# A change to a kernel

A Trainium2 kernel in Tile for eight cores. Each change is traced through the code before it is run; then its result is given, and at the end why.

## The inputs

From the reference program:

~~~python
D_MODEL = 1024
BATCH = 1
SEQ = 2048
DEPTH = 1
N_MIXERS = 4
MIXER_WIDTH = D_MODEL // 4
D_MIX = N_MIXERS * MIXER_WIDTH
SGU_HEADS = 4
SGU_CHUNK = 128
S5_GROUP = 16
S5_GROUPS = MIXER_WIDTH // S5_GROUP
S5_STATE = 64
S5_DT_MIN = 1e-3
S5_DT_MAX = 1e-1
LRU_HEADS = 4
LRU_CONV = 4
LRU_C = 8.0
FOX_HEADS = 4
FOX_HEAD_DIM = MIXER_WIDTH // FOX_HEADS
ATTN_BLOCK = 128
D_FF = 4 * D_MODEL
RMS_EPS = 1e-6
D_IN_PROJ = 8 * MIXER_WIDTH + FOX_HEADS
kernel_name = "hybrid_parallel_heads_sgu_s5_rglru_fox"
_first_inputs = setup_float32
_narrow_inputs = setup_float32
~~~

The reference program's inputs, by name, type and shape, before any split over the cores:

~~~text
x: bfloat16 [1, 2048, 1024]
norm1_g: bfloat16 [1, 1024]
w_in: bfloat16 [1, 1024, 2052]
sgu_norm_g: bfloat16 [1, 256]
sgu_w: bfloat16 [1, 4, 128, 128]
sgu_b: bfloat16 [1, 4, 128]
s5_lambda_re: bfloat16 [1, 16, 64]
s5_lambda_im: bfloat16 [1, 16, 64]
s5_log_dt: bfloat16 [1, 16]
s5_b_re: bfloat16 [1, 16, 64, 16]
s5_b_im: bfloat16 [1, 16, 64, 16]
s5_c_re: bfloat16 [1, 16, 16, 64]
s5_c_im: bfloat16 [1, 16, 16, 64]
s5_d: bfloat16 [1, 256]
s5_glu_w: bfloat16 [1, 256, 256]
s5_glu_b: bfloat16 [1, 256]
lru_conv_w: bfloat16 [1, 4, 256]
lru_conv_b: bfloat16 [1, 256]
lru_wa: bfloat16 [1, 4, 64, 64]
lru_ba: bfloat16 [1, 4, 64]
lru_wx: bfloat16 [1, 4, 64, 64]
lru_bx: bfloat16 [1, 4, 64]
lru_lambda: bfloat16 [1, 256]
fox_fgate_b: bfloat16 [1, 4]
mix_norm_g: bfloat16 [1, 1024]
w_out: bfloat16 [1, 1024, 1024]
norm2_g: bfloat16 [1, 1024]
w_mlp_in: bfloat16 [1, 1024, 4096]
w_mlp_out: bfloat16 [1, 4096, 1024]
final_g: bfloat16 [1024]
~~~

## The kernel

This version passes the check below. Parts that the changes do not touch are left out, as marked.

~~~python
import numpy as np
import ml_dtypes
import concourse.bass as bass
from concourse import mybir
BF = mybir.dt.bfloat16
F32 = mybir.dt.float32
AF = mybir.ActivationFunctionType
ALU = mybir.AluOpType
AX = mybir.AxisListType
EIGHT = ("core_a", "core_b", "hbm")
G8 = [list(range(8))]
EPS = 1e-6
NEG = -1.0e30
TWO_PI = 6.2831850
ONE2 = float(np.uint32(0x3F803F80).view(np.float32))
# ... lines 16 to 27 left out
def _tables():
    bf = ml_dtypes.bfloat16
    ident = np.eye(128, dtype=np.float32).astype(bf)
# ... lines 31 to 43 left out
    grid = np.concatenate([np.arange(17), 16 * np.arange(128)]).astype(np.float32)
    grid = np.broadcast_to(grid, (128, 145)).copy()
    return ident, onehot, masks.astype(bf), grid
def kernel(tc, ins, outs):
    nc = tc.nc
    V, S, T, P, SY = nc.vector, nc.scalar, nc.tensor, nc.gpsimd, nc.sync
# ... lines 50 to 56 left out
    with es:
# ... lines 58 to 60 left out
        sb = mixs.enter_context(tc.sbuf_pool(name="mix", bufs=1))
# ... lines 62 to 66 left out
        def mm(shape, dt=F32, name="mm"):
            return psM.tile(shape, dt, name=name, tag="mm")
        def sm(shape, dt=F32, name="sm"):
            return psS.tile(shape, dt, name=name, tag="sm")
# ... lines 71 to 74 left out
        def po_(shape, dt=F32, name="po"):
            return psO.tile(shape, dt, name=name, tag="po")
# ... lines 77 to 92 left out
        xt = pers.tile([128, 2, 1024], BF, name="xt")
        xin = ins["x"][0].rearrange("(b p) d -> b p d", p=128)
        for b in range(2):
            SY.dma_start(xt[:, b, :], xin[b])
        ident = pers.tile([128, 128], BF, name="ident")
        S.dma_start(ident[:], ident_d[:])
        grow = sb.tile([8, 128], BF, name="grow")
        S.dma_start(grow[:], flat(ins["norm1_g"][:]).rearrange("(r f) -> r f", f=128))
        lre = sb.tile([128, 1], BF, name="lre")
        lim = sb.tile([128, 1], BF, name="lim")
        ldt = sb.tile([128, 1], BF, name="ldt")
        for g in range(2):
            SY.dma_start(ldt[64 * g:64 * g + 64, :], ins["s5_log_dt"][0:1, g:g + 1].broadcast_to([64, 1]))
        SY.dma_start(lim[:], flat(ins["s5_lambda_im"][:]).unsqueeze(1))
        SY.dma_start(lre[:], flat(ins["s5_lambda_re"][:]).unsqueeze(1))
        grid = sb.tile([128, 145], F32, name="grid")
        SY.dma_start(grid[:], grid_d[:])
        w_in = ins["w_in"][0].rearrange("(k p) n -> p k n", p=128)
        win = winp.tile([128, 8, 2052], BF, name="win")
        for k4 in range(2):
            paced(win[:, 4 * k4:4 * k4 + 4, 1536:2052], w_in[:, 4 * k4:4 * k4 + 4, 1536:2052])
        bfb = sb.tile([128, 4], BF, name="bfb")
        SY.dma_start(bfb[:], ins["fox_fgate_b"][0:1, :].broadcast_to([128, 4]))
        lamc = sb.tile([128, 2], BF, name="lamc")
        for t in range(2):
            SY.dma_start(lamc[:, t:t + 1], ins["lru_lambda"][0, 128 * t:128 * t + 128].unsqueeze(1))
        paced(win[:, :, 1280:1536], w_in[:, :, 1280:1536], depth=2)
        braw = sb.tile([128, 2, 16], BF, name="braw")
        craw = sb.tile([32, 2, 2, 64], BF, name="craw")
# ... lines 122 to 124 left out
        for j, n in enumerate(("s5_c_re", "s5_c_im")):
            SY.dma_start(craw[:, j], ins[n][0].rearrange("g h p -> (g h) p").unsqueeze(1).broadcast_to([32, 2, 64]))
        SY.dma_start(drow[:], flat(ins["s5_d"][:]).unsqueeze(1))
        paced(win[:, :, 768:1024], w_in[:, :, 768:1024], depth=2)
        pid = SY.partition_id()
        oneh = pers.tile([128, 24], F32, name="oneh")
        SY.dma_start(oneh[:], onehot_d[bass.ds(pid, 1), :].broadcast_to([128, 24]))
        for lo, hi in ((512, 768), (1024, 1280), (0, 256), (256, 512)):
            paced(win[:, :, lo:hi], w_in[:, :, lo:hi], depth=2)
# ... lines 134 to 140 left out
        CW, CB, BA, BX, LAM, MG, N2, SGB = 0, 8, 10, 12, 14, 16, 24, 32
        masks = sb.tile([128, 512], BF, name="masks")
        SY.dma_start(masks[:], masks_d[bass.ds(pid, 1), :, :].rearrange("o p f -> (o p) f"))
        wg = sb.tile([128, 2, 2, 128], BF, name="wg")
        P.memset(wg[:], 0.0)
        for j, n in enumerate(("lru_wa", "lru_wx")):
            for hh in range(2):
                SY.dma_start(wg[64 * hh:64 * hh + 64, j, :, 64 * hh:64 * hh + 64],
# ... lines 149 to 152 left out
        SY.dma_start(sgg[:], ins["sgu_norm_g"][0:1, :].broadcast_to([128, 256]))
# ... lines 154 to 157 left out
        onec = pers.tile([128, 1], F32, name="onec")
        V.memset(onec[:], 1.0)
# ... lines 160 to 162 left out
        V.memset(onesb[:], 1.0)
        onesf = sb.tile([128, 128], F32, name="onesf")
        V.memset(onesf[:], 1.0)
        triu = sb.tile([128, 128], F32, name="triu")
        P.affine_select(triu[:], onesf[:], [[1, 128]], ALU.is_ge, 0.0, base=0, channel_multiplier=-1)
# ... lines 168 to 184 stand in the diff
        P.memset(gt[:], 0.0)
        P.memset(ca[:], 0.0)
        P.memset(wst[:], 0.0)
        bbb = sb.tile([128, 2, 32], BF, name="bbb")
        P.memset(bbb[:], 0.0)
        junk = pers.tile([128, 1024], BF, name="junk")
        junk2 = sb.tile([128, 256], BF, name="junk2")
        hx = sb.tile([128, 2, 1024], BF, name="hx", tag="hx")
        def rstd(ssn, n, name):
            r = sb.tile([128, n], F32, name=name + "_r")
            V.tensor_scalar(r[:], ssn, EPS, None, ALU.add)
            P.tensor_tensor(r[:], r[:], mhalf[:, 0:n], ALU.pow)
            return r
        def f32copy(src, shape, name):
            t = sb.tile(shape, F32, name=name)
            V.tensor_copy(t[:], src)
            return t
        ss1 = sb.tile([128, 2], F32, name="ss1")
# ... lines 203 to 239 stand in the diff
                for k in range(4):
                    kk = half * 4 + k
                    T.transpose(pt[:, k, :], hx[:, b, kk * 128:kk * 128 + 128], ident[:])
                if b == 0:
                    g = g1[:, half * 4:half * 4 + 4].unsqueeze(2).broadcast_to([128, 4, 128])
                    V.tensor_tensor(hT[:, half * 4:half * 4 + 4, b * 128:b * 128 + 128], pt[:], g, ALU.mult)
                else:
# ... lines 247 to 274 stand in the diff
        def proj(lo):
            pk = mm([128, 256], name="pk")
            for k in range(8):
                T.matmul(pk[:], lhsT=win[:, k, lo:lo + 128], rhs=hT[:, k, :], start=k == 0, stop=k == 7)
            return pk
        def do_k(t):
            pk = proj(1536 + 128 * t)
            for hh in range(2):
# ... lines 283 to 294 stand in the diff
                src = pq[64 * hh:64 * hh + 64, :].rearrange("p (b f) -> p b f", b=2)
                if hh == 0:
# ... lines 297 to 308 stand in the diff
        T.matmul(pcum[:, 0, :], lhsT=triu[:], rhs=fsp[:, 0, :], start=True, stop=True)
        T.matmul(pcum[:, 1, :], lhsT=onesf[:], rhs=fsp[:, 0, :], start=True, stop=False)
        T.matmul(pcum[:, 1, :], lhsT=triu[:], rhs=fsp[:, 1, :], start=False, stop=True)
        fcum = sb.tile([128, 3, 4], F32, name="fcum")
        V.tensor_copy(fcum[:], pcum[:])
        fall = sb.tile([128, 8, 4], F32, name="fall")
# ... lines 315 to 321 stand in the diff
        V.tensor_tensor(fac[:, 2:3], ai[:, 1:2], limf[:], ALU.mult)
        V.scalar_tensor_tensor(fac[:, 0:1], nre[:], lref[:], fac[:, 2:3], ALU.mult, ALU.add)
        V.tensor_tensor(fac[:, 3:4], nre[:], limf[:], ALU.mult)
        V.scalar_tensor_tensor(fac[:, 1:2], ai[:, 1:2], lref[:], fac[:, 3:4], ALU.mult, ALU.subtract)
        V.tensor_scalar(fac[:, 0:2], fac[:, 0:2], den[:], None, ALU.mult)
        bb = sb.tile([128, 2, 16], F32, name="bb")
# ... lines 328 to 330 left out
        V.scalar_tensor_tensor(bb[:, 0, :], braw[:, 0, :], fac[:, 0:1], btmp[:, 0, :], ALU.mult, ALU.subtract)
        V.scalar_tensor_tensor(bb[:, 1, :], braw[:, 1, :], fac[:, 0:1], btmp[:, 1, :], ALU.mult, ALU.add)
        def halves():
            for g in range(2):
                yield slice(64 * g, 64 * g + 64), slice(16 * g, 16 * g + 16)
        def cmul(dst, base, n, negate_im, E, tname):
            t = [sb.tile([128, 17, 16], F32, name="cm%d" % j, tag=tname[j]) for j in range(4)]
            arb = ar[:, 0:n].unsqueeze(2).broadcast_to([128, n, 16])
            aib = ai[:, 0:n].unsqueeze(2).broadcast_to([128, n, 16])
            bre = base[:, 0, :].unsqueeze(1).broadcast_to([128, n, 16])
            bim = base[:, 1, :].unsqueeze(1).broadcast_to([128, n, 16])
            E.tensor_tensor(t[0][:, 0:n, :], arb, bre, ALU.mult)
            E.tensor_tensor(t[1][:, 0:n, :], aib, bim, ALU.mult)
            E.tensor_tensor(t[2][:, 0:n, :], arb, bim, ALU.mult)
            E.tensor_tensor(t[3][:, 0:n, :], aib, bre, ALU.mult)
            for pp, cs in halves():
                E.tensor_tensor(dst[pp, 0, 0:n, cs], t[0][pp, 0:n, :], t[1][pp, 0:n, :], ALU.subtract)
                if negate_im:
                    V.scalar_tensor_tensor(dst[pp, 1, 0:n, cs], t[2][pp, 0:n, :], -1.0, t[3][pp, 0:n, :], ALU.mult, ALU.subtract)
# ... lines 350 to 365 stand in the diff
        V.tensor_reduce(foff[:], fmask[:].rearrange("p r h -> p h r"), AX.X, ALU.add)
        ncc = sb.tile([128, 2, 4], F32, name="ncc")
        V.tensor_tensor(ncc[:], fcum[:, 0:2, :], foff[:].unsqueeze(1).broadcast_to([128, 2, 4]), ALU.add)
        c3 = sb.tile([128, 2, 2, 4, 3], BF, name="c3")
        rem1 = sb.tile([128, 2, 4], F32, name="rem1")
        rem2 = sb.tile([128, 2, 4], F32, name="rem2")
        def dup(t):
            return t[:].unsqueeze(2).broadcast_to([128, 2, 2, 4])
# ... lines 374 to 378 left out
        pc3 = po_([24, 2, 128], BF, name="pc3")
        for b in range(2):
            T.transpose(pc3[:, b, :], c3[:, b].rearrange("p a h j -> p (a h j)"), ident[:])
        src_c = sb.tile([24, 256], BF, name="src_c")
        V.tensor_copy(src_c[:], pc3[:].rearrange("p b f -> p (b f)"))
        with tc.collective(replica_groups=G8, shared_outs=[kaug[:], qaug[:], vaug[:]], sems=1, stream="qkv") as cc:
            inc = 0
            inc += cc.remote_dma_broadcast_einops(kaug[0:64], src_k[:].rearrange("p a h f -> p (a h) f"), remote_sem=cc.sems[0], rearrange="R p S f -> S p R f")
            inc += cc.remote_dma_broadcast_einops(vaug[:, :, :, 0:64], src_v[:].rearrange("p a h b c -> p (a h) b c"), remote_sem=cc.sems[0], rearrange="R p S b c -> S p R b c")
# ... lines 388 to 403 stand in the diff
        src_u = sb.tile([32, 8, 256], BF, name="src_u")
        for t in range(2):
            pu = proj(512 + 128 * t)
            for s_ in range(4):
                if s_ % 2 == 0:
                    V.tensor_copy(src_u[:, 4 * t + s_, :], pu[32 * s_:32 * s_ + 32, :])
                else:
                    S.copy(src_u[:, 4 * t + s_, :], pu[32 * s_:32 * s_ + 32, :])
        with tc.collective(replica_groups=G8, shared_outs=[ust[:]], sems=1, stream="u") as cc:
            inc = 0
            for q in range(4):
                inc += cc.remote_dma_broadcast_einops(ust[32 * q:32 * q + 32, q:q + 2048], src_u[:], remote_sem=cc.sems[0], rearrange="R a S f -> S a (R f)")
            cc.wait_inc(cc.sems[0], inc, acquire=[ust[:]])
        pv = po_([128, NV], BF, name="pv")
# ... lines 418 to 424 stand in the diff
            for m in range(4):
                T.transpose(pw[:, m, :], wst[:, c, 12 - 4 * m:16 - 4 * m, :].rearrange("p a b -> p (a b)"), ident[:])
            S.copy(wT[:, c], pw[:])
        drf = f32copy(drow[:], [32, 1], "drf")
        ddiag = sb.tile([32, 32], BF, name="ddiag")
        V.tensor_scalar(ddiag[:], ident[0:32, 0:32], drf[:], None, ALU.mult)
        pg = sm([32, 16, 32], name="pg")
# ... lines 432 to 437 stand in the diff
        hb = sb.tile([128, 4], F32, name="hb")
        V.tensor_scalar(hb[:], vt[:, BA:BA + 4], 0.5, None, ALU.mult)
        cdiag = sb.tile([128, 4, 2, 128], BF, name="cdiag")
        for k in range(4):
            for t in range(2):
                P.tensor_scalar(cdiag[:, k, t, :], ident[:], vt[:, CW + 2 * k + t:CW + 1 + 2 * k + t], 0.0, ALU.mult, ALU.add)
        kf = kaug[:].rearrange("p r f -> p (r f)")
        src_o = sb.tile([128, 8, 64], BF, name="src_o")
        gate = []
        def s_chunk(i, c0):
# ... lines 448 to 451 left out
            T.matmul(ps[:, 0:cw], lhsT=qaug[0:67, i, :], rhs=kf[0:67, c0:c0 + cw], start=True, stop=not last)
            if last:
                T.matmul(ps[:, cw - 256:cw], lhsT=ident[:], rhs=masks[:, 0:256], start=False, stop=True)
            gate.append(V.tensor_reduce(mx[:, i, c0 // 512:c0 // 512 + 1], ps[:, 0:cw], AX.X, ALU.max, negate=True))
        chunks = [(i, c0) for i in range(8) for c0 in range(0, (2 * i + 2) * 128, 512)]
        s_next = iter(chunks)
        def s_steps(n):
            for _ in range(n):
                s_chunk(*next(s_next))
        def attn_shift(i0, n):
            nm = sb.tile([128, n], F32, name="nm%d" % i0)
            V.tensor_reduce(nm[:], mx[:, i0:i0 + n, :], AX.X, ALU.min)
# ... lines 464 to 467 left out
        def attn_shift2(i0, n, mh):
            pm = sm([2, n, 128], BF, name="pm")
            for j in range(n):
                T.transpose(pm[:, j, :], mh[:, j, :], ident[:])
            V.tensor_copy(qaug[96:98, i0:i0 + n, :], pm[:])
        pTs = {}
        def p_st(i, c0):
# ... lines 475 to 479 left out
            for j in range(c0, c0 + cn):
                last = j >= nk - 2
                o = ps[:, (j - c0) * 128:(j - c0) * 128 + 128]
                T.matmul(o, lhsT=kf[0:98, j * 128:j * 128 + 128], rhs=qaug[0:98, i, :], start=True, stop=not last)
                if last:
                    mc = 256 + 128 * (j - nk + 2)
                    T.matmul(o, lhsT=ident[:], rhs=masks[:, mc:mc + 128], start=False, stop=True)
            S.activation(pTs[i][:, c0:c0 + cn, :], ps[:, 0:cn * 128].rearrange("p (j f) -> p j f", f=128), AF.Exp)
# ... lines 488 to 491 left out
        def attn_p(i0, n, fillers=()):
            po = po_([128, 4, 65], name="po")
# ... lines 494 to 509 left out
            V.reciprocal(rs[:], po[:, 0:n, 64])
            V.tensor_tensor(src_o[:, i0:i0 + n, :], po[:, 0:n, 0:64], rs[:].unsqueeze(2).broadcast_to([128, n, 64]), ALU.mult)
        ynT = pers.tile([128, 8, 256], BF, name="ynT")
        gg = sb.tile([128, 2, 256], BF, name="gg")
        ga = sb.tile([128, 2, 512], BF, name="ga")
        def do_gate(t):
            pc = proj(1024 + 128 * t)
            S.activation(gg[:, t, :], pc[:], AF.Gelu_apprx_tanh)
        def do_a(b):
            pa = mm([128, 512], name="pa")
            for k in range(8):
                T.matmul(pa[:], lhsT=hT[:, k, 128 * b:128 * b + 128], rhs=win[:, k, 0:512], start=k == 0, stop=k == 7)
                if k in (3, 7):
                    s_steps(1)
            S.activation(ga[:, b, :], pa[:], AF.Gelu_apprx_tanh)
        def load_weights():
            w_out = ins["w_out"][0].rearrange("(k p) n -> p k n", p=128)
            for k2 in range(4):
                paced(wo[:, 2 * k2:2 * k2 + 2, :], w_out[:, 2 * k2:2 * k2 + 2, :], depth=2, after=gate[0] if k2 == 0 else None)
            for cg in range(16):
                lo = 256 * (cg % 8)
# ... lines 531 to 549 stand in the diff
            for m in range(4):
                T.matmul(pvs[:, c, :], lhsT=wT[:, c, m, :], rhs=ust[:, 4 * m + 3:4 * m + 3 + 16 * 127 + 1:16], start=m == 0, stop=m == 3)
# ... lines 552 to 559 stand in the diff
        V.tensor_tensor(t5[:], vv[:], sinB, ALU.mult)
        V.tensor_tensor(rt[:, 0, :], rt[:, 0, :], t5[:, 1, :], ALU.add)
        V.tensor_tensor(rt[:, 1, :], rt[:, 1, :], t5[:, 0, :], ALU.subtract)
        rs5 = sb.tile([128, 2, 128], F32, name="rs5", tag="ca2")
        for c in range(2):
            V.tensor_tensor_scan(rs5[:, c, :], rho[:], rt[:, c, :], 0.0, ALU.mult, ALU.add)
        V.tensor_tensor(rt[:], rs5[:], cosB, ALU.mult)
# ... lines 567 to 588 stand in the diff
            T.matmul(pY[:, 4 * m:16, :], lhsT=l, rhs=gt[:, 0:16 - 4 * m, :], start=m == 0, stop=False)
        for c in range(2):
            T.matmul(pY[:], lhsT=s5s[:, c, 0:128], rhs=ca[:, c, 1:17, :], start=False, stop=c == 1)
        ysrc = sb.tile([128, 512], BF, name="ysrc")
        S.activation(ysrc[:], pY[:].rearrange("p i c -> p (i c)"), AF.Gelu_apprx_tanh)
        yrec = sb.tile([128, 2, 8, 32], BF, name="yrec")
        with tc.collective(replica_groups=G8, shared_outs=[yrec[:]], sems=1, stream="yb") as cc:
            inc = 0
            for b in range(2):
# ... lines 598 to 616 stand in the diff
        S.activation(sq[:], tau[:], AF.Sqrt, scale=0.25)
        for t in range(2):
            S.activation(la[:, t, :], tr_[:, t, :], AF.Exp, bias=sp2[:, 2 + t:3 + t], scale=sp2[:, 2 + t:3 + t])
        trt = sb.tile([128, 2], F32, name="trt")
# ... lines 621 to 634 stand in the diff
                V.tensor_copy(lsum[:, 1, t:t + 1], lh[:, t, 255:256])
        lall = sb.tile([128, 8, 4], F32, name="lall")
        def lru_send():
            with tc.collective(replica_groups=G8, shared_outs=[lall[:]], sems=1, stream="lru") as cc:
                inc = cc.remote_dma_broadcast_einops(lall[:], lsum[:].rearrange("p a b -> p (a b)"), remote_sem=cc.sems[0], repeat="R p f -> S p R f")
# ... lines 640 to 648 left out
        one = lambda: s_steps(1)
        attn_p(0, 4, [one, lru_b, one, lru_scan, one, lru_send])
        s_steps(20 - len(gate))
        mh6 = attn_shift(6, 2)
        psg = sm([128, 4, 128], BF, name="psg")
        for h in range(4):
            T.transpose(psg[:, h, :], sgw[:, h, :], ident[:])
        sgT = sb.tile([128, 4, 128], BF, name="sgT")
        S.copy(sgT[:], psg[:])
# ... lines 658 to 664 stand in the diff
        ya = sb.tile([128, 2, 256], BF, name="ya")
        def sgu_v():
            for b in range(2):
                V.scalar_tensor_tensor(vn[:, :, b, :], ga[:, b, 256:512].rearrange("p (h c) -> p h c", h=4), rv[:, b:b + 1],
                                       sgg[:].rearrange("p (h c) -> p h c", h=4), ALU.mult, ALU.mult)
        def sgu_mix():
            px = mm([128, 4, 2, 64], name="px")
            for h in range(4):
                T.matmul(px[:, h], lhsT=sgT[:, h, :], rhs=vn[:, h, :, :], start=True, stop=True)
            for h in range(4):
                V.scalar_tensor_tensor(ya[:, :, 64 * h:64 * h + 64], px[:, h], vt[:, SGB + h:SGB + 1 + h], ga[:, :, 64 * h:64 * h + 64], ALU.add, ALU.mult)
        gst = {}
# ... lines 677 to 683 stand in the diff
            yb = sb.tile([128, 2, 256], BF, name=name + "_yb", tag="g_yb")
            for b in range(2):
                V.tensor_scalar(yb[:, b, :], y[:, b, :], r[:, b:b + 1], amp, ALU.mult, ALU.mult)
            pt = sm([128, 2, 2, 128], BF, name=name + "_pt")
            for b in range(2):
                for t in range(2):
                    T.transpose(pt[:, t, b, :], yb[:, b, 128 * t:128 * t + 128], ident[:])
            for t in range(2):
                g = vt[:, MG + cblk + t:MG + 1 + cblk + t]
# ... lines 693 to 699 left out
        yc = sb.tile([128, 2, 256], F32, name="yc", tag="L0")
        ycb = sb.tile([128, 2, 256], BF, name="ycb")
        s2 = sb.tile([128, 2, 256], BF, name="s2")
        ssc = sb.tile([128, 2], F32, name="ssc")
        rcb = sb.tile([128, 2, 2], BF, name="rcb")
        def lru_fin():
            for t in range(2):
                V.tensor_tensor_scan(lend[:, t, :], lall[:, :, t], lall[:, :, 2 + t], 0.0, ALU.mult, ALU.add)
            for t in range(2):
# ... lines 709 to 723 stand in the diff
            V.tensor_tensor(rcb[:, 1, :], rc[:], rcb[:, 0, :], ALU.subtract)
            pR = sm([128, 256], name="pR")
            for b in range(2):
                for j in range(2):
                    T.matmul(pR[:, 128 * b:128 * b + 128], lhsT=rcb[:, j, b:b + 1].broadcast_to([128, 128]), rhs=ident[:], start=j == 0, stop=j == 1)
            for t in range(2):
                V.scalar_tensor_tensor(ynT[:, 4 + t, :], ycb[:, t, :], vt[:, MG + 4 + t:MG + 5 + t], pR[:], ALU.mult, ALU.mult)
        yrf = yrec[:].rearrange("p b r c -> p b (r c)")
        ybT = sb.tile([128, 2, 2, 128], BF, name="ybT")
        yg = sb.tile([128, 2, 256], F32, name="yg", tag="tau")
        tg = sb.tile([128, 2, 256], F32, name="tg", tag="ix")
        def glu1():
            pyt = sm([128, 2, 2, 128], BF, name="pyt")
# ... lines 737 to 743 stand in the diff
                for t in range(2):
                    T.matmul(pgl[:, b, :], lhsT=ybT[:, b, t, :], rhs=glw[:, t, :], start=t == 0, stop=False)
                T.matmul(pgl[:, b, :], lhsT=onesb[0:1, :], rhs=glb[:], start=False, stop=True)
            S.activation(tg[:], pgl[:], AF.Tanh, scale=0.5)
        def glu3():
            V.scalar_tensor_tensor(yg[:], tg[:], 1.0, yrf, ALU.add, ALU.mult)
# ... lines 750 to 756 left out
        group_out(yg, 2, "gb_", amp=0.5, perm=True)
        x2f = pers.tile([128, 2, 1024], F32, name="x2f")
        x2b = sb.tile([128, 2, 1024], BF, name="x2b", tag="hx")
        h2T = pers.tile([128, 8, 256], BF, name="h2T")
        pws = {}
        for b in range(2):
            for n in range(2):
                pw = (st if b == 0 else pt_)([128, 512], name="pwo")
                cs = slice(512 * n, 512 * n + 512)
                T.matmul(pw[:], lhsT=ident[:], rhs=xt[:, b, cs], start=True, stop=False)
                for k in (0, 1, 4, 5, 2, 3):
                    T.matmul(pw[:], lhsT=ynT[:, k, 128 * b:128 * b + 128], rhs=wo[:, k, cs], start=False, stop=False)
                pws[b, n] = pw
        ssd = sb.tile([128, 2], F32, name="ssd")
        S.activation(junk[:, 0:256], yd[:, 0, :], AF.Square, scale=1.0 / 16, accum_out=ssd[:, 0:1])
        V.scalar_tensor_tensor(junk2[:], yd[:, 1, :], 1.0 / 256, yd[:, 1, :], ALU.mult, ALU.mult, accum_out=ssd[:, 1:2])
        rd = rstd(ssd[:], 2, "rd")
        pdt = sm([128, 2, 2, 128], BF, name="pdt")
# ... lines 775 to 777 left out
        for b in range(2):
            for t in range(2):
                T.transpose(pdt[:, b, t, :], ydn[:, b, 128 * t:128 * t + 128], ident[:])
            for t in range(2):
                g = vt[:, MG + 6 + t:MG + 7 + t]
# ... lines 783 to 786 left out
        for b in range(2):
            for n in range(2):
                pw = pws[b, n]
                cs = slice(512 * n, 512 * n + 512)
                for k in range(6, 8):
                    T.matmul(pw[:], lhsT=ynT[:, k, 128 * b:128 * b + 128], rhs=wo[:, k, cs], start=False, stop=k == 7)
                if n == 0:
                    V.tensor_copy(x2b[:, b, cs], pw[:])
                else:
                    S.copy(x2b[:, b, cs], pw[:])
        for b in range(2):
            for n in range(2):
                pt = (mm if n == 0 else po_)([128, 4, 128], BF, name="pt2")
                for k in range(4):
                    kk = n * 4 + k
                    T.transpose(pt[:, k, :], x2b[:, b, kk * 128:kk * 128 + 128], ident[:])
                if n == 0:
                    g = vt[:, N2 + n * 4:N2 + n * 4 + 4].unsqueeze(2).broadcast_to([128, 4, 128])
                    V.tensor_tensor(h2T[:, n * 4:n * 4 + 4, b * 128:b * 128 + 128], pt[:], g, ALU.mult)
                else:
                    for k in range(4):
                        kk = n * 4 + k
                        S.mul(h2T[:, kk, b * 128:b * 128 + 128], pt[:, k, :], vt[:, N2 + kk:N2 + kk + 1])
# ... lines 810 to 819 left out
        sb = late
        ss2 = sb.tile([128, 2], F32, name="ss2")
        for b in range(2):
            S.activation(junk[:], x2f[:, b, :], AF.Square, scale=1.0 / 32, accum_out=ss2[:, b:b + 1])
        rsq = sb.tile([128, 2], F32, name="rsq")
        V.tensor_scalar(rsq[:], ss2[:], EPS, None, ALU.add)
        V.reciprocal(rsq[:], rsq[:])
# ... lines 827 to 829 left out
        for m in range(32):
            ph = mm([128, 256], name="ph")
# ... lines 832 to 840 left out
        for b in range(2):
# ... lines 842 to 844 left out
            for n in range(2):
                cs = slice(512 * n, 512 * n + 512)
                pm0 = st([128, 512], name="pm0")
                for m in range(32):
                    T.matmul(pm0[:], lhsT=hid[:, m, 128 * b:128 * b + 128], rhs=w2t[m][:, cs], start=m == 0, stop=m == 31)
                V.scalar_tensor_tensor(x3[:, cs], pm0[:], rsq[:, b:b + 1], x2f[:, b, cs], ALU.mult, ALU.add)
                S.activation(junk[:, 0:512], x3[:, cs], AF.Square, scale=1.0 / 32, accum_out=ss3[:, n:n + 1])
                if n == 0:
                    V.tensor_scalar(ss3[:, 0:1], ss3[:, 0:1], EPS, None, ALU.add)
                    V.tensor_tensor(x3[:, cs], x3[:, cs], fgb[:, cs], ALU.mult)
            r3 = sb.tile([128, 1], F32, name="r3%d" % b)
            V.tensor_tensor(r3[:], ss3[:, 0:1], ss3[:, 1:2], ALU.add)
            P.tensor_tensor(r3[:], r3[:], mhalf[:, 0:1], ALU.pow)
# ... lines 858 to 864 left out
~~~

## The check

Each version is built for the chip and then run in the instruction-level simulator with its race detector on. The run must end, and the outputs must be finite and agree with the reference within bounds. A version can fail by a data race, a semaphore race, a deadlock, NaN or inf, wrong values, a read of memory that it has not written, or a refusal by the build. The simulator fills memory that was never written with NaN and refuses most reads of bytes that still belong to an earlier tile. Tile gives a tile its slot at its first write; tiles of one tag take their slots in the order in which the code first writes them, while other ready work may be reordered; a deadlock over slots is found when the kernel is built. The race detector takes semaphore waits and drains, with what follows from them, as order. Queue order serves between TensorE's matmuls and transposes, except in the row-tile case below; on another engine it does not order a compute instruction's write after an earlier compute instruction's read, whatever the distance. It also counts as data races, when nothing orders them, two engines on one PSUM bank and 32-partition quadrant, reads included; two matmuls from different row tiles of one tiling mode into one bank and quadrant; and two Pool instructions in which different Q7 cores both read or both write the same 16 partitions, the cores being counted from each operand's start partition. A wait on an engine's compute instruction covers its earlier compute instructions. Most reads of SBUF or PSUM bytes last written under another tensor's name are refused, padding included.

## Change 1, to the kernel above

~~~diff
--- before.py
+++ after.py
@@ -168,17 +168,10 @@
         kaug = sb.tile([98, 8, 256], BF, name="kaug")
         qaug = sb.tile([98, 8, 128], BF, name="qaug")
         vaug = sb.tile([128, 8, 2, 80], BF, name="vaug")
-        V.memset(kaug[64:96, :, :].rearrange("p r f -> p (r f)").bitcast(F32), 0.0)
-        V.memset(kaug[96:98, :, :].rearrange("p r f -> p (r f)").bitcast(F32), ONE2)
-        V.memset(qaug[64:96, :, :].rearrange("p r f -> p (r f)").bitcast(F32), 0.0)
-        V.memset(qaug[64:67, :, :].rearrange("p r f -> p (r f)").bitcast(F32), ONE2)
+        ust = sb.tile([128, 2052], BF, name="ust")
+        mx = sb.tile([128, 8, 4], F32, name="mx")
+        s5s = sb.tile([128, 2, 130], BF, name="s5s")
         P.memset(vaug[:, :, :, 64:65], 1.0)
-        ust = sb.tile([128, 2052], BF, name="ust")
-        V.memset(ust[:, 0:4], 0.0)
-        mx = sb.tile([128, 8, 4], F32, name="mx")
-        V.memset(mx[:], 3.0e38)
-        s5s = sb.tile([128, 2, 130], BF, name="s5s")
-        V.memset(s5s[:, :, 0:1], 0.0)
         gt = sb.tile([128, 16, 32], BF, name="gt")
         ca = sb.tile([128, 2, 17, 32], BF, name="ca")
         wst = sb.tile([128, 2, 16, 32], BF, name="wst")
@@ -203,37 +196,28 @@
         V.scalar_tensor_tensor(hx[:, 1, :], xt[:, 0, :], 1.0 / 1024, xt[:, 0, :], ALU.mult, ALU.mult, accum_out=ss1[:, 0:1])
         S.activation(junk[:], xt[:, 1, :], AF.Square, scale=1.0 / 32, accum_out=ss1[:, 1:2])
         r1 = [rstd(ss1[:, b:b + 1], 1, "n1%d" % b) for b in range(2)]
+        limf = f32copy(lim[:], [128, 1], "limf")
+        dtt = sb.tile([128, 1], F32, name="dtt")
+        S.activation(dtt[:], ldt[:], AF.Exp)
         pg1 = sm([128, 8], BF, name="pg1")
         T.transpose(pg1[:], grow[:], ident[0:8, 0:8])
         g1 = sb.tile([128, 8], F32, name="g1")
         V.tensor_copy(g1[:], pg1[:])
-        lref = f32copy(lre[:], [128, 1], "lref")
-        limf = f32copy(lim[:], [128, 1], "limf")
-        dtt = sb.tile([128, 1], F32, name="dtt")
-        S.activation(dtt[:], ldt[:], AF.Exp)
-        den = sb.tile([128, 1], F32, name="den")
-        V.tensor_tensor(den[:], lref[:], lref[:], ALU.mult)
-        V.scalar_tensor_tensor(den[:], limf[:], limf[:], den[:], ALU.mult, ALU.add)
-        V.reciprocal(den[:], den[:])
         thp = sb.tile([128, 1], F32, name="thp")
         V.tensor_scalar(thp[:], limf[:], dtt[:], 1.0 / (2.0 * np.pi), ALU.mult, ALU.mult)
-        xdt = sb.tile([128, 1], F32, name="xdt")
-        V.tensor_tensor(xdt[:], lref[:], dtt[:], ALU.mult)
-        magt = sb.tile([128, 17], F32, name="magt")
-        S.activation(magt[:], grid[:, 0:17], AF.Exp, scale=xdt[:])
         tph = sb.tile([128, 2, 145], F32, name="tph")
         V.tensor_scalar(tph[:, 0, :], grid[:], thp[:], None, ALU.mult)
         V.tensor_scalar(tph[:, 1, :], grid[:], thp[:], 0.25, ALU.mult, ALU.add)
+        V.tensor_scalar(hx[:, 0, :], xt[:, 0, :], r1[0][:], None, ALU.mult)
         rnd = sb.tile([128, 2, 145], F32, name="rnd")
         MAGIC = 12582912.0
         V.tensor_scalar(rnd[:], tph[:], MAGIC, None, ALU.add)
         V.tensor_scalar(rnd[:], rnd[:], MAGIC, None, ALU.subtract)
+        V.tensor_scalar(hx[:, 1, :], xt[:, 1, :], r1[1][:], None, ALU.mult)
         V.tensor_tensor(tph[:], tph[:], rnd[:], ALU.subtract)
         sc = sb.tile([128, 2, 145], F32, name="sc")
         S.activation(sc[:], tph[:], AF.Sin, scale=TWO_PI)
         hT = sb.tile([128, 8, 256], BF, name="hT")
-        for b in range(2):
-            V.tensor_scalar(hx[:, b, :], xt[:, b, :], r1[b][:], None, ALU.mult)
         for b in range(2):
             for half in range(2):
                 pt = (st if half == 0 else pt_)([128, 4, 128], BF, name="pt")
@@ -247,28 +231,31 @@
                     for k in range(4):
                         kk = half * 4 + k
                         S.mul(hT[:, kk, 128:256], pt[:, k, :], g1[:, kk:kk + 1])
-        fyl = sb.tile([128, 10], F32, name="fyl")
-        V.tensor_copy(fyl[:, 8:10], lamc[:])
-        pf = po_([128, 2, 4], name="pf")
-        for b in range(2):
-            for k in range(8):
-                T.matmul(pf[:, b, :], lhsT=hT[:, k, 128 * b:128 * b + 128], rhs=win[:, k, 2048:2052], start=k == 0, stop=k == 7)
-        fy = fyl[:, 0:8].rearrange("p (b h) -> p b h", b=2)
-        V.tensor_tensor(fy, pf[:], bfb[:].unsqueeze(1).broadcast_to([128, 2, 4]), ALU.add)
-        fa = sb.tile([128, 10], F32, name="fa")
-        V.scalar_tensor_tensor(fa[:], fyl[:], -1.0, fyl[:], ALU.mult, ALU.max)
-        fe = sb.tile([128, 10], F32, name="fe")
-        S.activation(fe[:], fa[:], AF.Exp, scale=-1.0)
-        fl = sb.tile([128, 10], F32, name="fl")
-        S.activation(fl[:], fe[:], AF.Ln, bias=onec[:])
-        fm = sb.tile([128, 10], F32, name="fm")
-        V.tensor_scalar(fm[:], fyl[:], -1.0, 0.0, ALU.mult, ALU.max)
+        lref = f32copy(lre[:], [128, 1], "lref")
+        xdt = sb.tile([128, 1], F32, name="xdt")
+        V.tensor_tensor(xdt[:], lref[:], dtt[:], ALU.mult)
+        magt = sb.tile([128, 17], F32, name="magt")
+        S.activation(magt[:], grid[:, 0:17], AF.Exp, scale=xdt[:])
+        den = sb.tile([128, 1], F32, name="den")
+        V.tensor_tensor(den[:], lref[:], lref[:], ALU.mult)
+        V.scalar_tensor_tensor(den[:], limf[:], limf[:], den[:], ALU.mult, ALU.add)
+        V.reciprocal(den[:], den[:])
         ar = sb.tile([128, 17], F32, name="ar")
         ai = sb.tile([128, 17], F32, name="ai")
         V.tensor_tensor(ar[:], magt[:], sc[:, 1, 0:17], ALU.mult)
         V.tensor_tensor(ai[:], magt[:], sc[:, 0, 0:17], ALU.mult)
         sinT = sc[:, 0, 17:145]
         cosT = sc[:, 1, 17:145]
+        fyl = sb.tile([128, 10], F32, name="fyl")
+        V.tensor_copy(fyl[:, 8:10], lamc[:])
+        fy = fyl[:, 0:8].rearrange("p (b h) -> p b h", b=2)
+        V.memset(kaug[64:96, :, :].rearrange("p r f -> p (r f)").bitcast(F32), 0.0)
+        V.memset(kaug[96:98, :, :].rearrange("p r f -> p (r f)").bitcast(F32), ONE2)
+        V.memset(qaug[64:96, :, :].rearrange("p r f -> p (r f)").bitcast(F32), 0.0)
+        V.memset(qaug[64:67, :, :].rearrange("p r f -> p (r f)").bitcast(F32), ONE2)
+        V.memset(ust[:, 0:4], 0.0)
+        V.memset(mx[:], 3.0e38)
+        V.memset(s5s[:, :, 0:1], 0.0)
         src_k = sb.tile([64, 2, 4, 256], BF, name="src_k")
         src_q = sb.tile([64, 2, 4, 128], BF, name="src_q")
         src_v = sb.tile([128, 2, 4, 2, 64], BF, name="src_v")
@@ -283,12 +270,13 @@
                 V.tensor_copy(src_k[:, 0, 2 * t + hh, :], pk[64 * hh:64 * hh + 64, :])
                 S.copy(src_k[:, 1, 2 * t + hh, :], pk[64 * hh:64 * hh + 64, :])
         def do_v(b):
-            pvv = mm([128, 256], name="pvv")
+            pvv = mm([128, 260], name="pvv")
             for k in range(8):
-                T.matmul(pvv[:], lhsT=hT[:, k, 128 * b:128 * b + 128], rhs=win[:, k, 1792:2048], start=k == 0, stop=k == 7)
-            pv4 = pvv[:].rearrange("p (h c) -> p h c", h=4)
+                T.matmul(pvv[:], lhsT=hT[:, k, 128 * b:128 * b + 128], rhs=win[:, k, 1792:2052], start=k == 0, stop=k == 7)
+            V.tensor_tensor(fy[:, b, :], pvv[:, 256:260], bfb[:], ALU.add)
+            pv4 = pvv[:, 0:256].rearrange("p (h c) -> p h c", h=4)
             V.tensor_copy(src_v[:, 0, :, b, :], pv4)
-            S.copy(src_v[:, 1, :, b, :], pv4)
+            return pv4
         def do_q(t):
             pq = proj(1280 + 128 * t)
             for hh in range(2):
@@ -297,12 +285,25 @@
                     V.tensor_scalar(src_q[:, :, 2 * t + hh, :], src, 0.125, None, ALU.mult)
                 else:
                     S.mul(src_q[:, :, 2 * t + hh, :], src, 0.125)
+        pvA = do_v(0)
+        pvB = do_v(1)
+        fa = sb.tile([128, 10], F32, name="fa")
+        V.scalar_tensor_tensor(fa[:], fyl[:], -1.0, fyl[:], ALU.mult, ALU.max)
+        fm = sb.tile([128, 10], F32, name="fm")
+        V.tensor_scalar(fm[:], fyl[:], -1.0, 0.0, ALU.mult, ALU.max)
+        fe = sb.tile([128, 10], F32, name="fe")
+        S.activation(fe[:], fa[:], AF.Exp, scale=-1.0)
+        fl = sb.tile([128, 10], F32, name="fl")
+        S.activation(fl[:], fe[:], AF.Ln, bias=onec[:])
+        for b, pv4 in ((0, pvA), (1, pvB)):
+            V.tensor_copy(src_v[:, 1, :, b, :], pv4)
         do_k(0)
-        do_k(1)
         fspl = sb.tile([128, 10], F32, name="fspl")
         V.tensor_tensor(fspl[:], fm[:], fl[:], ALU.add)
         fsp = fspl[:, 0:8].rearrange("p (b h) -> p b h", b=2)
-        do_v(0)
+        pct = sm([128, 2, 32], BF, name="pct")
+        for j in range(2):
+            T.transpose(pct[:, j, :], craw[:, j, :, :].rearrange("p a b -> p (a b)"), ident[0:32, 0:32])
         pcum = po_([128, 3, 4], name="pcum")
         T.matmul(pcum[:, 2, :], lhsT=onesf[:], rhs=fsp[:, 0, :], start=True, stop=False)
         T.matmul(pcum[:, 2, :], lhsT=onesf[:], rhs=fsp[:, 1, :], start=False, stop=True)
@@ -315,7 +316,7 @@
         with tc.collective(replica_groups=G8, shared_outs=[fall[:]], sems=1, stream="f") as cc:
             inc = cc.remote_dma_broadcast_einops(fall[:], fcum[:, 2, :], remote_sem=cc.sems[0], repeat="R p f -> S p R f")
             cc.wait_inc(cc.sems[0], inc, acquire=[fall[:]])
-        do_v(1)
+        do_k(1)
         nre = sb.tile([128, 1], F32, name="nre")
         V.tensor_scalar(nre[:], ar[:, 1:2], -1.0, None, ALU.add)
         fac = sb.tile([128, 4], F32, name="fac")
@@ -350,16 +351,21 @@
                 else:
                     E.tensor_tensor(dst[pp, 1, 0:n, cs], t[2][pp, 0:n, :], t[3][pp, 0:n, :], ALU.add)
         cmul(wst, bb, 16, False, P, ("tau", "ix", "la", "ti"))
-        for pp, cs in halves():
-            V.tensor_copy(bbb[pp, :, cs], bb[pp])
-        do_q(0)
-        pct = sm([128, 2, 32], BF, name="pct")
-        for j in range(2):
-            T.transpose(pct[:, j, :], craw[:, j, :, :].rearrange("p a b -> p (a b)"), ident[0:32, 0:32])
-        do_q(1)
         cz = sb.tile([128, 2, 16], F32, name="cz")
         for pp, cs in halves():
             V.tensor_copy(cz[pp], pct[pp, :, cs])
+        do_q(0)
+        cmul(ca, cz, 17, True, V, ("ca0", "ca1", "ca2", "ca3"))
+        do_q(1)
+        for pp, cs in halves():
+            V.tensor_copy(bbb[pp, :, cs], bb[pp])
+        cx = sb.tile([128, 2, 260], BF, name="cx")
+        hsrc = sb.tile([128, 2, 4], BF, name="hsrc")
+        for t in range(2):
+            pc = proj(768 + 128 * t)
+            S.copy(cx[:, t, 4:260], pc[:])
+            S.copy(hsrc[:, t, :], pc[:, 252:256])
+        hall = sb.tile([128, 8, 2, 4], BF, name="hall")
         fmask = sb.tile([128, 8, 4], F32, name="fmask")
         foff = sb.tile([128, 4], F32, name="foff")
         V.tensor_tensor(fmask[:], fall[:], oneh[:, 8:16].unsqueeze(2).broadcast_to([128, 8, 4]), ALU.mult)
@@ -388,16 +394,6 @@
             inc += cc.remote_dma_broadcast_einops(qaug[0:64], src_q[:].rearrange("p a h f -> p (a h) f"), remote_sem=cc.sems[0], rearrange="R p S f -> S p R f")
             inc += cc.remote_dma_broadcast_einops(kaug[64:67], src_c[:], remote_sem=cc.sems[0], rearrange="R (S j) f -> S j R f", sizes={"j": 3})
             cc.wait_inc(cc.sems[0], inc, acquire=[kaug[:], qaug[:], vaug[:]])
-        cx = sb.tile([128, 2, 260], BF, name="cx")
-        for t in range(2):
-            pc = proj(768 + 128 * t)
-            if t == 0:
-                V.tensor_copy(cx[:, t, 4:260], pc[:])
-            else:
-                S.copy(cx[:, t, 4:260], pc[:])
-        hsrc = sb.tile([128, 2, 4], BF, name="hsrc")
-        V.tensor_copy(hsrc[:], cx[:, :, 256:260])
-        hall = sb.tile([128, 8, 2, 4], BF, name="hall")
         with tc.collective(replica_groups=G8, shared_outs=[hall[:]], sems=1, stream="halo") as cc:
             inc = cc.remote_dma_broadcast_einops(hall[:], hsrc[:], remote_sem=cc.sems[0], repeat="R p t f -> S p R t f")
             cc.wait_inc(cc.sems[0], inc, acquire=[hall[:]])
@@ -418,7 +414,6 @@
         T.transpose(pv[:], vrow[:], ident[0:NV, 0:NV])
         vt = pers.tile([128, NV], F32, name="vt")
         V.tensor_copy(vt[:], pv[:])
-        cmul(ca, cz, 17, True, V, ("ca0", "ca1", "ca2", "ca3"))
         wT = sb.tile([128, 2, 4, 128], BF, name="wT")
         for c in range(2):
             pw = (sm if c == 0 else po_)([128, 4, 128], BF, name="pw")
@@ -432,6 +427,10 @@
         T.matmul(pg[:], lhsT=bbb[:, 0, :], rhs=ca[:, 0, 0:16, :], start=True, stop=False)
         T.matmul(pg[:], lhsT=bbb[:, 1, :], rhs=ca[:, 1, 0:16, :], start=False, stop=False)
         T.matmul(pg[:, 0, :], lhsT=ident[0:32, 0:32], rhs=ddiag[:], start=False, stop=True)
+        for q in range(4):
+            (V.tensor_copy if q % 2 == 0 else S.copy)(gt[32 * q:32 * q + 32, 3 - q:16, :], pg[:, 0:13 + q, :])
+        rho = sb.tile([128, 128], F32, name="rho")
+        V.tensor_copy(rho[:], magt[:, 16:17].broadcast_to([128, 128]))
         sp2 = sb.tile([128, 4], F32, name="sp2")
         V.tensor_scalar(sp2[:, 0:2], fspl[:, 8:10], 2.0, None, ALU.mult)
         V.tensor_scalar(sp2[:, 2:4], fspl[:, 8:10], -4.0, None, ALU.mult)
@@ -531,19 +530,39 @@
                 for k4 in range(2):
                     paced(wm1[cg // 8][:, 4 * k4:4 * k4 + 4, lo:lo + 256], w1[:, 4 * k4:4 * k4 + 4, 256 * cg:256 * cg + 256], depth=2)
             SY.dma_start(fgb[:], ins["final_g"][:].unsqueeze(0).broadcast_to([128, 1024]))
+        do_gate(0)
+        do_gate(1)
         s_steps(2)
-        do_gate(0)
+        hm = sb.tile([128, 8, 8], F32, name="hm")
+        ohp = oneh[:, 0:8].unsqueeze(2).broadcast_to([128, 8, 8])
+        V.tensor_tensor(hm[:], hall[:].rearrange("p r t f -> p r (t f)"), ohp, ALU.mult)
+        hsel = sb.tile([128, 8], F32, name="hsel")
+        V.tensor_reduce(hsel[:], hm[:].rearrange("p r f -> p f r"), AX.X, ALU.add)
+        V.tensor_copy(cx[:, :, 0:4], hsel[:].rearrange("p (t f) -> p t f", t=2))
+        xc = sb.tile([128, 2, 256], BF, name="xc")
+        for t in range(2):
+            pc = mm([128, 256], name="pcv")
+            for k in range(4):
+                T.matmul(pc[:], lhsT=cdiag[:, k, t, :], rhs=cx[:, t, 1 + k:257 + k], start=k == 0, stop=k == 3)
+            S.activation(xc[:, t, :], pc[:], AF.Identity, bias=vt[:, CB + t:CB + 1 + t])
+        tr_ = sb.tile([128, 2, 256], F32, name="tr_", tag="L0")
+        trs = sb.tile([128, 2], F32, name="trs")
+        ti_ = sb.tile([128, 2, 256], F32, name="ti_", tag="ti")
+        tau = sb.tile([128, 2, 256], F32, name="tau", tag="tau")
+        la = sb.tile([128, 2, 256], F32, name="la", tag="la")
+        lsum = sb.tile([128, 2, 2], F32, name="lsum")
+        for t in range(2):
+            pg2 = mm([128, 2, 256], name="pg2")
+            for j in range(2):
+                T.matmul(pg2[:, j, :], lhsT=wg[:, j, t, :], rhs=xc[:, t, :], start=True, stop=True)
+            S.activation(tr_[:, t, :], pg2[:, 0, :], AF.Tanh, bias=hb[:, t:t + 1], scale=0.5, accum_out=trs[:, t:t + 1])
+            S.activation(ti_[:, t, :], pg2[:, 1, :], AF.Tanh, bias=hb[:, 2 + t:3 + t], scale=0.5)
+            S.activation(tau[:, t, :], tr_[:, t, :], AF.Tanh, bias=sp2[:, t:t + 1], scale=sp2[:, t:t + 1])
         s_steps(2)
-        do_gate(1)
-        V.tensor_copy(gt[0:32, 3:16, :], pg[:, 0:13, :])
-        S.copy(gt[32:64, 2:16, :], pg[:, 0:14, :])
-        s_steps(2)
+        do_a(0)
         mh0 = attn_shift(0, 4)
-        V.tensor_copy(gt[64:96, 1:16, :], pg[:, 0:15, :])
-        S.copy(gt[96:128, 0:16, :], pg[:, 0:16, :])
-        do_a(0)
+        do_a(1)
         attn_shift2(0, 4, mh0)
-        do_a(1)
         vv = sb.tile([128, 2, 128], F32, name="vv", tag="ca3")
         pvs = mm([128, 2, 128], name="pvs")
         for c in range(2):
@@ -552,8 +571,6 @@
         S.copy(vv[:], pvs[:])
         rt = sb.tile([128, 2, 128], F32, name="rt", tag="ca0")
         t5 = sb.tile([128, 2, 128], F32, name="t5", tag="ca1")
-        rho = sb.tile([128, 128], F32, name="rho")
-        V.tensor_copy(rho[:], magt[:, 16:17].broadcast_to([128, 128]))
         cosB = cosT.unsqueeze(1).broadcast_to([128, 2, 128])
         sinB = sinT.unsqueeze(1).broadcast_to([128, 2, 128])
         V.tensor_tensor(rt[:], vv[:], cosB, ALU.mult)
@@ -567,22 +584,7 @@
         V.tensor_tensor(t5[:], rs5[:], sinB, ALU.mult)
         V.tensor_tensor(s5s[:, 0, 1:129], rt[:, 0, :], t5[:, 1, :], ALU.subtract)
         V.tensor_tensor(s5s[:, 1, 1:129], rt[:, 1, :], t5[:, 0, :], ALU.add)
-        hm = sb.tile([128, 8, 8], F32, name="hm")
-        ohp = oneh[:, 0:8].unsqueeze(2).broadcast_to([128, 8, 8])
-        V.tensor_tensor(hm[:], hall[:].rearrange("p r t f -> p r (t f)"), ohp, ALU.mult)
-        hsel = sb.tile([128, 8], F32, name="hsel")
-        V.tensor_reduce(hsel[:], hm[:].rearrange("p r f -> p f r"), AX.X, ALU.add)
-        V.tensor_copy(cx[:, :, 0:4], hsel[:].rearrange("p (t f) -> p t f", t=2))
-        xc = sb.tile([128, 2, 256], BF, name="xc")
-        for t in range(2):
-            pc = mm([128, 256], name="pcv")
-            for k in range(4):
-                T.matmul(pc[:], lhsT=cdiag[:, k, t, :], rhs=cx[:, t, 1 + k:257 + k], start=k == 0, stop=k == 3)
-            if t == 0:
-                V.tensor_scalar(xc[:, t, :], pc[:], vt[:, CB + t:CB + 1 + t], None, ALU.add)
-            else:
-                S.activation(xc[:, t, :], pc[:], AF.Identity, bias=vt[:, CB + t:CB + 1 + t])
-        s_steps(1)
+        s_steps(3)
         pY = sm([128, 16, 32], name="pY")
         for m in range(4):
             l = ust[:, 4 * m + 3:4 * m + 3 + 16 * 127 + 1:16]
@@ -598,19 +600,6 @@
                 inc += cc.remote_dma_broadcast_einops(yrec[:, b], ysrc[b::2, :], remote_sem=cc.sems[0],
                                                       rearrange="R (S a) (i c) -> S (a i) R c", sizes={"a": 8, "i": 16})
             cc.wait_inc(cc.sems[0], inc, acquire=[yrec[:]])
-        tr_ = sb.tile([128, 2, 256], F32, name="tr_", tag="L0")
-        trs = sb.tile([128, 2], F32, name="trs")
-        ti_ = sb.tile([128, 2, 256], F32, name="ti_", tag="ti")
-        tau = sb.tile([128, 2, 256], F32, name="tau", tag="tau")
-        la = sb.tile([128, 2, 256], F32, name="la", tag="la")
-        lsum = sb.tile([128, 2, 2], F32, name="lsum")
-        for t in range(2):
-            pg2 = mm([128, 2, 256], name="pg2")
-            for j in range(2):
-                T.matmul(pg2[:, j, :], lhsT=wg[:, j, t, :], rhs=xc[:, t, :], start=True, stop=True)
-            S.activation(tr_[:, t, :], pg2[:, 0, :], AF.Tanh, bias=hb[:, t:t + 1], scale=0.5, accum_out=trs[:, t:t + 1])
-            S.activation(ti_[:, t, :], pg2[:, 1, :], AF.Tanh, bias=hb[:, 2 + t:3 + t], scale=0.5)
-            S.activation(tau[:, t, :], tr_[:, t, :], AF.Tanh, bias=sp2[:, t:t + 1], scale=sp2[:, t:t + 1])
         s_steps(1)
         mh4 = attn_shift(4, 2)
         sq = sb.tile([128, 2, 256], F32, name="sq", tag="sq")
@@ -621,14 +610,15 @@
         V.scalar_tensor_tensor(trt[:], trs[:], 256.0, sp2[:, 2:4], ALU.add, ALU.mult)
         S.activation(lsum[:, 0, :], trt[:], AF.Exp)
         ix = sb.tile([128, 2, 256], F32, name="ix", tag="ix")
-        V.scalar_tensor_tensor(ix[:], ti_[:], 1.0, xc[:], ALU.add, ALU.mult)
+        P.tensor_scalar(ti_[:], ti_[:], 1.0, 1.0, ALU.add, ALU.mult)
+        P.tensor_tensor(ix[:], ti_[:], xc[:], ALU.mult)
         attn_shift2(4, 2, mh4)
         s_steps(1)
         lh = sb.tile([128, 2, 256], F32, name="lh", tag="tau")
         lb = ti_
         def lru_b():
-            V.scalar_tensor_tensor(ix[:], la[:], 1.0, ix[:], ALU.add, ALU.mult)
-            V.tensor_tensor(lb[:], sq[:], ix[:], ALU.mult)
+            P.tensor_tensor(ix[:], sq[:], ix[:], ALU.mult)
+            V.scalar_tensor_tensor(lb[:], la[:], 1.0, ix[:], ALU.add, ALU.mult)
         def lru_scan():
             for t in range(2):
                 V.tensor_tensor_scan(lh[:, t, :], la[:, t, :], lb[:, t, :], 0.0, ALU.mult, ALU.add)
@@ -658,7 +648,7 @@
         P.affine_select(sgT[:], sgT[:], [[0, 4], [1, 128]], ALU.is_ge, 0.0, base=0, channel_multiplier=-1)
         ssv = sb.tile([128, 2], F32, name="ssv")
         for b in range(2):
-            V.scalar_tensor_tensor(junk2[:], ga[:, b, 256:512], 1.0 / 256, ga[:, b, 256:512], ALU.mult, ALU.mult, accum_out=ssv[:, b:b + 1])
+            S.activation(junk[:, 0:256], ga[:, b, 256:512], AF.Square, scale=1.0 / 16, accum_out=ssv[:, b:b + 1])
         rv = rstd(ssv[:], 2, "nv")
         attn_shift2(6, 2, mh6)
         vn = sb.tile([128, 4, 2, 64], BF, name="vn")
@@ -677,7 +667,7 @@
         def group_ss(y, name, amp=1.0):
             ss = sb.tile([128, 2], F32, name=name + "_ss")
             for b in range(2):
-                V.scalar_tensor_tensor(junk2[:], y[:, b, :], amp * amp / 256, y[:, b, :], ALU.mult, ALU.mult, accum_out=ss[:, b:b + 1])
+                S.activation(junk[:, 0:256], y[:, b, :], AF.Square, scale=amp / 16, accum_out=ss[:, b:b + 1])
             gst[name] = rstd(ss[:], 2, name)
         def group_out(y, cblk, name, amp=1.0, perm=False):
             r = gst[name]
@@ -709,15 +699,14 @@
                 V.scalar_tensor_tensor(lpk[:, t, :], lend[:, t, :], 1.0, oneh[:, 0:8], ALU.mult, ALU.mult, accum_out=hin[:, t:t + 1])
             for t in range(2):
                 V.tensor_tensor_scan(yc[:, t, :], la[:, t, :], lb[:, t, :], hin[:, t:t + 1], ALU.mult, ALU.add)
-            V.tensor_tensor(ycb[:], yc[:], gg[:], ALU.mult)
-            V.tensor_tensor(s2[:], ycb[:], ycb[:], ALU.mult)
+            P.tensor_tensor(ycb[:], yc[:], gg[:], ALU.mult)
+            S.activation(s2[:], ycb[:], AF.Square, scale=1.0 / 16)
         def lru_norm():
             pss = sm([128, 2], name="pss")
             for b in range(2):
                 for t in range(2):
                     T.matmul(pss[:, b:b + 1], lhsT=s2[:, t, 128 * b:128 * b + 128], rhs=onesb[:, 0:1], start=t == 0, stop=t == 1)
-            V.tensor_scalar(ssc[:], pss[:], 1.0 / 256, None, ALU.mult)
-            gst["rc"] = rstd(ssc[:], 2, "rc")
+            gst["rc"] = rstd(pss[:], 2, "rc")
         def lru_norm2():
             rc = gst["rc"]
             V.tensor_copy(rcb[:, 0, :], rc[:])
@@ -737,7 +726,7 @@
             for b in range(2):
                 for t in range(2):
                     T.transpose(pyt[:, b, t, :], yrf[:, b, 128 * t:128 * t + 128], ident[:])
-            V.tensor_copy(ybT[:], pyt[:])
+            S.copy(ybT[:], pyt[:])
         def glu2():
             pgl = mm([128, 2, 256], name="pgl")
             for b in range(2):
~~~

### Trace

1. The diff, hunk by hunk.
- 168: the V memsets of kaug, qaug, ust, mx and s5s leave; the tiles stay.
- 203: limf and dtt move up, lref, xdt, magt and den leave; the two hx scalings are split around the rnd work.
- 247: pf and its matmuls go; lref, xdt, magt and den return, fyl gets its name, and the memsets return.
- 283: pvv grows to [128,260]; fy is written in do_v, which returns pv4.
- 297: do_v(0), do_v(1), fa, fm, fe, fl and the second src_v copies come before do_k(0); pct (tag sm) moves up.
- 315 and 350: do_k(1) replaces do_v(1); cz, cmul(ca), bbb, cx and hsrc are reordered.
- 388, 418, 432: the old cx block and cmul go; the gt copies and rho come right after pg.
- 531 to 598: the halo select, convolution and gates move before do_a; the s_steps counts change.
- 621: the ix and lb products are regrouped, partly on Pool.
- 658, 677, 709, 737: sums of squares go to ScalarE, ycb to Pool, ssc is bypassed, and ybT is copied by ScalarE.

2. Moved memsets. Can the zeroing of kaug wipe out a peer's rows 64:67? `V.memset(kaug[64:96...], 0.0)` still stands in code before the collective with `shared_outs=[kaug[:], qaug[:], vaug[:]]`, so its write is a dependency of handing the buffer over. ust columns 0:4 overlap the arrivals at `q:q+2048`, and that memset likewise precedes stream "u". qaug gets 0 on 64:96, then ONE2 on 64:67, in that order. kaug rows 96:98 get ONE2. mx is filled before the first s_chunk, and s5s column 0 before pY. Each first reader therefore finds its writer under the same name.

3. Opening. hx[:,1,:] is scratch output of the first sum of squares, and later receives `xt[:, 1, :]` times r1[1]; both transposes come after both scalings. thp needs limf and dtt, both ready. magt needs xdt, which needs lref: all now precede ar and ai. grid has 145 columns, and sc is filled by Sin before `ar`. No use comes before its definition.

4. The forget gate inside pvv. 260 fp32 columns are 1040 bytes, within one 2 KiB bank. rhs `win[:, k, 1792:2052]` is 260 wide and lies within the loaded 1536:2052. Columns 256:260 are win 2048:2052, as pf used. `fy[:, b, :]` takes [128,4] from PSUM plus bfb [128,4] from SBUF, one PSUM input. Both halves and fyl[:,8:10] are written before fa. fa = max(-y,y) and fm = max(-y,0) are unchanged.

5. Does holding pvA while pvB is written lock up tag mm? The depth of mm is left out. With two slots, the third mm tile, do_k(0)'s pk, waits for pvA's readers: the fy add, the src_v[:,0] copy and the src_v[:,1] copy. None needs pk. With one slot, pvB would need pvA's second copy, which itself needs only pvA as data. There is no circular dependence through data in either case.

6. pct. craw is [32,2,2,64], each slice [32,128], transposed to [128,32]. Its readers are the cz copies, after cmul(wst). The next sm tile is pw for c=0, later in code, so pct is released by then. pct's readers depend on nothing in sm.

7. cmul(ca) now runs after cz and before bbb; bbb comes before `lhsT=bbb[:, 0, :]`. Tags ca0 to ca3 pass to rt, t5, rs5 and vv afterwards. Tags tau, ix, la and ti belong first to cmul(wst), then to tau, ix, la and ti_; the gate block is still after it. lh takes tau once sq has read it, as before. L0 goes tr_, then yc.

8. Halo. cx columns 256:260 are pc 252:256, exactly what `S.copy(hsrc[:, t, :], pc[:, 252:256])` sends. The hsel copy fills cx 0:4 before the convolution reads from column 1. hall is acquired by stream "halo", well before hm. The convolution's last trip k=3 reads 4:260, all written.

9. gt by hand: q=0 puts pg 0:13 in rows 3:16; q=1 puts 0:14 in 2:16; q=2 puts 0:15 in 1:16; q=3 puts 0:16 in 0:16. These equal the four removed copies. VectorE and ScalarE both read pg's bank, which would be a collision if simultaneous; Tile serialises a same-bank pair of two engines within one tensor.

10. Step counts. The chunks for i=0..7 number 1,1,2,2,3,3,4,4, total 20. Now s_steps(2), s_steps(2) and do_a(0) with two give 6, just what attn_shift(0,4) needs. do_a(1) brings 8, s_steps(3) 11, s_steps(1) 12, and attn_shift(4,2) needs 6+3+3=12. The next step gives 13, the three fillers 16, and `20 - len(gate)` the remaining four. mx is never read too early, and the iterator does not run out.

11. Gates. hb, sp2, wg, cdiag, vt and oneh are all defined before the moved block. pg2 is 2 KiB, one bank; its two products each start and stop, so one start clearing bits in the bank costs nothing. xc from Identity plus bias equals the old add.

12. Regrouped products. ti_ becomes ti+1, ix = (ti+1)·xc, then sq·ix, then lb = (la+1)·ix; the product is the same. lb is ti_, overwritten after Pool has read it into ix, a dependency Tile tracks. The Pool operands are all SBUF, starting at partition 0, so each Q7 core meets only its own 16 partitions. The Trainium skill bars Pool from PSUM, and yc, gg and ycb are SBUF too.

13. Norms. Square with scale amp/16 gives amp²y²/256, matching the old sums. s2 now carries 1/256, so pss is already the mean and `rstd(pss[:], 2, "rc")` needs no scaling; its PSUM read is on VectorE, and the power on Pool works on the SBUF tile r. bf16 keeps the same relative precision in s2. junk rewrites are tracked accesses. ssc is now declared but never written or read; as a slot is given at first write, it takes none.

14. ybT has pyt's shape and is copied by ScalarE from a bf16 PSUM tile, a legal read. No tile grows in SBUF, so space is unaffected.

15. Weighing: every moved read keeps its writer, and the algebra and counts agree. The riskiest new access is the late pv4 read out of two held mm slots, closed by the src_v[:,1] loop standing before do_k(0). What remains is the unseen mm depth and the idle ssc. The forecast is a pass.

Verdict before the run: it passes the check (chance of passing: 83 in 100).

### Result

The version passed the check.

## Why change 1 passed

A near version produced NaN or inf:

~~~text
concourse.bass_interp.WorkerFailure: Worker process crashed during simulation: 2 (exit code 1), 4 (exit code 1), 6 (exit code 1), 8 (exit code 1)
Worker 2 raised bass_rust.NonfiniteError: dt.float32@pst_1015_set:[[512, 128], [1, 512]]_acted has 31092 nonfinite elements, 47.442626953125%
(The other workers' errors are in this exception's `raised`, and on stderr.)
~~~

From that version to this one:

~~~diff
--- before.py
+++ after.py
@@ -585,5 +585,5 @@
         V.tensor_tensor(s5s[:, 0, 1:129], rt[:, 0, :], t5[:, 1, :], ALU.subtract)
         V.tensor_tensor(s5s[:, 1, 1:129], rt[:, 1, :], t5[:, 0, :], ALU.add)
-        s_steps(1)
+        s_steps(3)
         pY = sm([128, 16, 32], name="pY")
         for m in range(4):
~~~

The place most easily broken is the count of score chunks ahead of each shift. Rows 0 to 7 have 1, 1, 2, 2, 3, 3, 4, 4 chunks, so `attn_shift(4, 2)` needs the first 12. This version issues 2 + 2, two in each `do_a`, then `s_steps(3)` and `s_steps(1)`: 4, 6, 8, 11, 12. That is enough.

The near version differs only in `s_steps(1)` for `s_steps(3)`, which gives 10. The missing two are row 5's chunks at 512 and 1024. Their `mx` entries still hold the `3.0e38` of `V.memset(mx[:], 3.0e38)`, and `ALU.min` passes over it. The shift then comes from keys 0 to 511 alone. Keys with much larger scores are likely what overflows `AF.Exp` in `p_st`. The message reports 31092 nonfinite elements under the name `pst_1015`, in the pattern `[[512, 128], [1, 512]]`, which is 128 rows of 512 elements, and 31092 of 65536 is 47.44%. It does not name row 5, but row 5 is the only row whose shift the changed line leaves short.

Both versions still reach 20 through `s_steps(20 - len(gate))`, so the iterator never runs out. Nor is there a race or an unwritten read: the late reductions follow the shift's read, a dependency Tile tracks, and the memset of `mx` had written the entries that the shift reads. The deciding rule comes from the code: a row's shift must follow all its reductions. The parent also reached 12, as 6 + 4 + 1 + 1.

On a chip. No chip run of this version is shown, and a pass in the simulator leaves that open.

The trace in hindsight. The forecast was right. Step 10 decided it: its 6, 8, 11, 12, 13, 16 and the last four recount correctly, and it tied 12 to `attn_shift(4,2)`. It did not say what a short count does. Step 15 ranked the held `pv4` slots as the riskiest access, while the near run fails on the step count.

Step 5 rests on the left-out depth of `mm`; its one-slot case also leans on the scheduler moving that copy ahead, and is not run. The pass settles for the actual depth that no slot deadlock arises, and that the idle `ssc` is harmless.

To carry over. When a change moves filler work that issues score chunks between softmax shifts, recount the chunks issued before each shift against those its rows need. A neutral initial value in the maximum buffer hides a shortfall until the exponential.
